# A change to a kernel

A Trainium2 kernel in Tile. Each change is traced through the code before it is run; then its result is given, and at the end why.

## The inputs

From the reference program:

~~~python
D_MODEL = 1024
BATCH = 1
SEQ = 256
DEPTH = 2
GRID_W = 64
CTX_LEN = 256
N_HEADS = 8
N_KV_HEADS = 2
HEAD_DIM = 128
Q_PER_KV = N_HEADS // N_KV_HEADS
ROPE_THETA = 10000.0
Q_BLOCK = 128
GLA_HEADS = 4
GLA_DK = D_MODEL // 2 // GLA_HEADS
GLA_DV = D_MODEL // GLA_HEADS
GLA_RANK = 16
GLA_TAU = 16.0
GLA_CHUNK = 64
CONV_CH = D_MODEL
CONV_WIDTH = 31
D_FF = -(-8 * D_MODEL // (3 * 256)) * 256
ALPHA = (2.0 * DEPTH) ** 0.25
BETA = (8.0 * DEPTH) ** -0.25
NORM_EPS = 1e-6
ATT_Q = N_HEADS * HEAD_DIM
ATT_KV = N_KV_HEADS * HEAD_DIM
GLA_K = GLA_HEADS * GLA_DK
GLA_V = GLA_HEADS * GLA_DV
N_BRANCH = 3
MEM_SPLITS = (ATT_KV, ATT_KV, GLA_K, GLA_V, 2 * GLA_RANK)
REST_SPLITS = (ATT_Q, GLA_K, GLA_V, 2 * CONV_CH, N_BRANCH * D_MODEL)
MEM_COLS = sum(MEM_SPLITS)
IN_COLS = MEM_COLS + sum(REST_SPLITS)
kernel_name = 'hybrid_gla_conformer_gqa_diffusion_trunk'
_drawn_inputs = setup_inputs
def setup_inputs(seed: int = 0) -> dict:
    key = jax.random.key(seed)
    ks = jax.random.split(key, 27)
    def nrm(i, shape, scale):
        return jax.random.normal(ks[i], shape, jnp.float32) * scale
    D = D_MODEL
    L = DEPTH
    return {
        'x': nrm(0, (BATCH, SEQ, D), 1.0),
        'c': nrm(1, (BATCH, D), 1.0),
        'ctx': nrm(2, (BATCH, CTX_LEN, D), 1.0),
        'c_ctx': nrm(3, (D,), 1.0),
        'w_ada': nrm(4, (L, D, 6 * D), 0.3 * D ** -0.5),
        'b_ada': nrm(5, (L, 6 * D), 0.02),
        'w_in': nrm(6, (L, D, IN_COLS), D ** -0.5),
        'q_norm': 1.0 + nrm(7, (L, HEAD_DIM), 0.02),
        'k_norm': 1.0 + nrm(8, (L, HEAD_DIM), 0.02),
        'w_att_o': nrm(9, (L, ATT_Q, D), ATT_Q ** -0.5),
        'gla_w_a2': nrm(10, (L, 2, GLA_RANK, GLA_K), GLA_RANK ** -0.5),
        'gla_b_a': nrm(11, (L, 2, GLA_K), 0.5),
        'gla_norm': 1.0 + nrm(12, (L, GLA_DV), 0.02),
        'w_gla_o': nrm(13, (L, GLA_V, D), GLA_V ** -0.5),
        'conv_w_dw': nrm(14, (L, CONV_WIDTH, 1, CONV_CH), CONV_WIDTH ** -0.5),
        'conv_b_dw': nrm(15, (L, CONV_CH), 0.02),
        'conv_ln_g': 1.0 + nrm(16, (L, CONV_CH), 0.02),
        'conv_ln_b': nrm(17, (L, CONV_CH), 0.02),
        'w_conv_o': nrm(18, (L, CONV_CH, D), CONV_CH ** -0.5),
        'w_out': nrm(19, (L, D, D), BETA * D ** -0.5),
        'ln1_g': 1.0 + nrm(20, (L, D), 0.02),
        'ln1_b': nrm(21, (L, D), 0.02),
        'w_ff_gate': nrm(22, (L, D, D_FF), D ** -0.5),
        'w_ff_up': nrm(23, (L, D, D_FF), D ** -0.5),
        'w_ff_down': nrm(24, (L, D_FF, D), BETA * D_FF ** -0.5),
        'ln2_g': 1.0 + nrm(25, (L, D), 0.02),
        'ln2_b': nrm(26, (L, D), 0.02),
    }
def setup_inputs(seed=0):
    import zlib
    import numpy as np
    out = dict(_drawn_inputs(seed))
    spreads = {}
    factors = {'ctx': 8.0,
     'c_ctx': 8.0,
     'b_ada': 6.691,
     'q_norm': 8.0,
     'k_norm': 8.0,
     'w_att_o': 7.242,
     'gla_w_a2': 8.0,
     'gla_b_a': 8.0,
     'gla_norm': 28.108,
     'conv_b_dw': 8.0,
     'conv_ln_g': 29.324,
     'conv_ln_b': 28.357}
    for name, (base, spread) in spreads.items():
        noise = np.random.default_rng([zlib.crc32(name.encode()), seed]).standard_normal(out[name].shape)
        drawn = base * np.exp(spread * noise) if base else spread * noise
        out[name] = jnp.asarray(drawn.astype(out[name].dtype))
    for name, factor in factors.items():
        out[name] = (out[name] * factor).astype(out[name].dtype)
    return out
~~~

## The kernel

This version passes the check below. Parts that the changes do not touch are left out, as marked.

~~~python
import math
import numpy as np
import concourse.bacc as bacc
import concourse.bass as bass
import concourse.tile as tile
from concourse import mybir
from concourse.bass_utils import run_bass_kernel_spmd
from concourse.masks import make_identity
# ... lines 9 to 14 stand in the diff
DEPTH = 2
D = 1024
KC = 8
# ... lines 18 to 20 left out
CW = 31
DFF = 2816
FC = DFF // 128
# ... lines 24 to 30 stand in the diff
FM_KG, FM_QG, FM_R, FM_GA, FM_GG, FM_GATE = 0, 4, 8, 16, 24, 32
C_TAP, C_CB, C_CG, C_CBETA, C_BA, C_GN, C_QN, C_KN, NCOL = 0, 248, 256, 264, 272, 280, 282, 283, 284
# ... lines 33 to 44 stand in the diff
        return f"{s}_{self.n}"
    def T(self, tag, shape, dt=F32, name=None):
        return self.pool.tile(shape, dt, tag=tag, bufs=self.BUFS[tag], name=self.nm(name or tag))
    def PS(self, tag, shape=(128, 512)):
# ... lines 49 to 68 stand in the diff
            nc.gpsimd.tensor_scalar(out=t[:, :n], in0=in_, scalar1=mul, scalar2=add, op0=ALU.mult, op1=ALU.add)
        nc.gpsimd.tensor_tensor(out=out, in0=t[:, :n], in1=self.mhalf.to_broadcast([128, n]), op=ALU.pow)
    def split(self, hi, lo, src, eng=None):
        nc = self.nc
        nc.scalar.activation(out=hi, in_=src, func=AF.Copy)
        (eng or nc.vector).tensor_tensor(out=lo, in0=src, in1=hi.bitcast(F32), op=ALU.subtract)
    def wload(self, src, n=1024):
        nc, tc = self.nc, self.tc
        with tc.high_priority(offset=3000):
            raw = self.T("raw", [128, 1024])
            nc.sync.dma_start(out=raw[:, :n], in_=src)
            hi = self.T("whi", [128, 1024], F32R)
# ... lines 81 to 89 stand in the diff
    def fm(self, src, ps, mov, m=128):
        hi, lo = self.wload(src, KC * m)
        for k in range(KC):
            s = slice(k * m, (k + 1) * m)
            self.mm3(ps, (hi[:, s], lo[:, s]), mov[k], k == 0, k == KC - 1)
    def tm(self, srcs, stat, tiles, ncol=512, pss=None):
        pss = [self.PS("mm") for _ in tiles]
        nk = 2 * len(srcs)
        for j, src in enumerate(srcs):
            hi, lo = self.wload(src, 2 * ncol)
            for i, t in enumerate(tiles):
                for kk in range(2):
# ... lines 102 to 108 stand in the diff
                    mm(o, xl, hi[:, s], start=False, stop=(k == nk - 1))
            self.step()
        return pss
    def consts(self):
        nc, I, cp = self.nc, self.I, self.cpool
# ... lines 114 to 116 left out
        self.ident = C("ident", [128, 128])
# ... lines 118 to 129 left out
        nc, I = self.nc, self.I
# ... lines 131 to 133 left out
    def layer_consts(self, l):
        nc, I = self.nc, self.I
        cols = self.cpool.tile([128, NCOL], F32, tag="cols", bufs=1, name=self.nm("cols"))
        nc.sync.dma_start(out=cols, in_=I["cols"][l])
        half = self.T("half", [128, NCOL])
        nc.vector.tensor_scalar(out=half, in0=cols, scalar1=0.5, scalar2=None, op0=ALU.mult)
# ... lines 140 to 157 stand in the diff
    def ada_gen(self, l, r, res):
        nc, I = self.nc, self.I
        ps = self.PS("mm")
        for k in range(KC):
            for hf in range(2):
                raw = self.T("raw", [128, 1024])
                c0 = r * 2048 + hf * 1024
                nc.sync.dma_start(out=raw, in_=I["w_ada"][l, k * 128:(k + 1) * 128, c0:c0 + 1024])
                for g in range(2):
                    gg = 2 * hf + g
# ... lines 168 to 176 stand in the diff
            nc.tensor.transpose(tr[:, t, :], m[:, t * 128:(t + 1) * 128], self.ident)
        mc = self.T("mc", [128, 32], name="modcol")
# ... lines 179 to 182 left out
        if r == 0:
            for s in range(2):
                nc.vector.tensor_scalar(out=mc[:, s * 16 + 8:s * 16 + 16], in0=mc[:, s * 16 + 8:s * 16 + 16],
                                        scalar1=1.0, scalar2=None, op0=ALU.add)
        if r == 2:
# ... lines 188 to 203 stand in the diff
        nc.vector.bn_aggr(out=mv, in_=st)
        rs = self.T("sm", [128, 1])
        self.rstd(rs, mv[:, 1:2], None, EPS, 1)
        return mv, rs
    def modulate(self, xn, s, shc, scc, h, col):
        nc = self.nc
        for k2 in range(0, KC, 2):
# ... lines 211 to 215 left out
            for kk in range(2):
# ... lines 217 to 222 left out
                nc.vector.tensor_scalar(out=t, in0=tr[:, kk, :], scalar1=scc[:, k:k + 1], scalar2=shc[:, k:k + 1],
                                        op0=ALU.mult, op1=ALU.add)
                nc.vector.tensor_tensor(out=lo[:, a], in0=t, in1=hi[:, a].bitcast(F32), op=ALU.subtract)
# ... lines 226 to 234 stand in the diff
        nc.scalar.activation(out=self.v[:, t, :], in_=ps[:, 256:512], func=AF.Copy)
        kn = self.T("h1", [128, 2, 128], name="kn")
# ... lines 237 to 272 stand in the diff
            nc.tensor.transpose(tr[:, h, :], qr[:, h, :], self.ident)
        qT = self.T("qt", [128, 4, 128], name="qT")
        nc.scalar.activation(out=qT, in_=tr, func=AF.Copy, scale=1.0 if rope else self.col[:, C_QN:C_QN + 1])
        self.qT[(t, n)] = (qT, sc)
    def attend(self, st, n, oa, ntok):
        nc = self.nc
        ko = 0 if st == 0 else 256
        nk = 512 - ko
# ... lines 281 to 287 stand in the diff
                ps = self.PS("sd")
                nc.tensor.matmul(ps[:, :nk], qT[:, hh, :], self.kT[:, n, ko:512], start=True, stop=True)
                mx = self.T("sm", [128, 1])
                nc.vector.tensor_reduce(out=mx, in_=ps[:, :nk], op=ALU.max, axis=AX.X)
# ... lines 292 to 298 stand in the diff
                ri = self.T("sm", [128, 1])
                nc.vector.reciprocal(out=ri, in_=sm)
                nc.vector.tensor_scalar(out=P[:, :nk], in0=P[:, :nk], scalar1=ri, scalar2=None, op0=ALU.mult)
# ... lines 302 to 326 stand in the diff
                nc.vector.tensor_scalar(out=sums[s][:, d, 0:256], in0=ps[:, s * 256:(s + 1) * 256], scalar1=b,
                                        scalar2=0.0, op0=ALU.add, op1=ALU.min)
# ... lines 329 to 339 left out
    def gla_head(self, h, kq, vg, og, last):
# ... lines 341 to 344 left out
        X, at = {}, {}
        order = (1, 0)
# ... lines 347 to 399 left out
        S = {}
        for s in order:
            need = [(0, 0), (1, 1)] if s == 0 else [(0, 0), (0, 1), (1, 1), (1, 0)]
# ... lines 403 to 409 stand in the diff
                before[(0, 0)], before[(1, 1)] = S[0], S[1]
            for r in range(len(need) // 2):
                up = self.PS("sd", (128, 2, 256))
                for d in range(2):
# ... lines 414 to 420 stand in the diff
                    else:
                        e = E[s][:, d, NSUM - 2 + c:NSUM - 1 + c]
# ... lines 423 to 456 left out
    def conv_gen(self, ys, grp, ntok, hl):
        nc = self.nc
        cpg = 512 // ntok
        y = ys[grp]
        for ci in range(cpg):
            k = grp * cpg + ci
            tap = lambda t: self.hcol[:, C_TAP + k * CW + t:C_TAP + k * CW + t + 1]
            cb = self.col[:, C_CB + k:C_CB + k + 1]
# ... lines 465 to 481 stand in the diff
                nc.gpsimd.tensor_tensor(out=self.csum_v(ntok), in0=self.csum_v(ntok), in1=yv, op=ALU.add)
            yield
    def csum_v(self, ntok):
        return self.csum.rearrange("p (s t) -> p s t", t=256)[:, :ntok // 256, :]
    def conv_fin(self, ys, ntok, hl):
        nc = self.nc
        cpg = 512 // ntok
        ng = KC // cpg
        pm = self.PS("sd")
# ... lines 491 to 503 stand in the diff
                nc.gpsimd.tensor_copy(av, sq)
            else:
# ... lines 506 to 509 left out
        for t in range(nt):
            nc.tensor.matmul(pv[:, t:t + 1], acc[:, t * 128:(t + 1) * 128], self.onecol, start=True, stop=True)
        var = self.T("sm", [128, 4])
# ... lines 513 to 519 stand in the diff
        pr = self.PS("sd")
        for t in range(nt):
# ... lines 522 to 563 stand in the diff
                                    op0=ALU.subtract, op1=ALU.mult)
            nc.vector.tensor_tensor(out=u[n], in0=u[n], in1=ln[0][:, a], op=ALU.mult)
            nc.vector.tensor_tensor(out=u[n], in0=u[n], in1=ln[1][:, a], op=ALU.add)
            nc.sync.dma_start(out=xdst[t][:, a], in_=u[n])
            if nxt is not None:
                nc.vector.bn_stats(out=st[:, n, :], in_=u[n])
# ... lines 570 to 602 stand in the diff
            mv, rs = self.stats(st)
            for n in range(2):
                nc.vector.tensor_scalar(out=x[n], in0=x[n], scalar1=mv[:, 0:1], scalar2=rs, op0=ALU.subtract,
                                        op1=ALU.mult)
            xn[t] = x
            if t == 1:
# ... lines 609 to 614 stand in the diff
        mgd = [tc.dram_tile([8, 128, 512], F32, name=f"mgd{i}") for i in range(2 * DEPTH)]
        xsrc = I["x"]
# ... lines 617 to 619 left out
    def layer(self, l, xn, mod, x0, x1, x2, mgd):
        nc, tc, I = self.nc, self.tc, self.I
        last = l == DEPTH - 1
        tiles = [0, 1] if last else [0, 1, 2, 3]
        ntok = 128 * len(tiles)
        cpg = 512 // ntok
        ng = KC // cpg
# ... lines 627 to 629 left out
        def step(n=1):
            if ada:
                try:
                    next(ada[0])
                except StopIteration:
                    ada.pop(0)
            self.step(n)
        def movs(units):
# ... lines 638 to 655 stand in the diff
        stat = lambda t, k: (h[k][0][:, t * 128:(t + 1) * 128], h[k][1][:, t * 128:(t + 1) * 128])
# ... lines 657 to 676 stand in the diff
        for t in range(4):
            self.k_proc(t, pss[t], t < 2)
        pg = self.PS("mm")
# ... lines 680 to 700 stand in the diff
            self.fm(I["wfm"][l, FM_KG + hd], ps, h)
            for s in range(2):
                nc.scalar.activation(out=kq[s][:, 0, :], in_=ps[:, s * 256:(s + 1) * 256], func=AF.Copy)
            step()
            ps = self.PS("mm")
            self.fm(I["wfm"][l, FM_QG + hd], ps[:, :ntok], hx)
            for s in range(ntok // 256):
# ... lines 708 to 714 stand in the diff
                    o = pss[t][:, :256]
                    for kk in range(4):
                        k = 4 * j + kk
                        s = slice(kk * 256, (kk + 1) * 256)
                        xh, xl = stat(t, k)
                        mm(o, xh, hi[:, s], start=(k == 0), stop=False)
                        mm(o, xh, lo[:, s], start=False, stop=False)
                        mm(o, xl, hi[:, s], start=False, stop=(k == KC - 1))
                step()
# ... lines 724 to 747 stand in the diff
                if i < 2:
                    nc.sync.dma_start(out=mgd[i][g], in_=p)
                else:
                    hi, lo = pair()
                    self.split(hi, lo, p)
                    out.append((hi, lo))
            return out
# ... lines 755 to 769 stand in the diff
        finish([fin])
        branch(1, hl_cv, 2, None)
# ... lines 772 to 778 stand in the diff
        finish(heads)
        while ada:
            step()
# ... lines 782 to 788 stand in the diff
            hi, lo = pair()
            self.split(hi, lo, th)
            ogs.append((hi, lo))
        mg = branch(2, ogs, 1, sg)
        def tok(units):
            def f(t, k):
# ... lines 795 to 807 stand in the diff
        mov = movs(h2)
# ... lines 809 to 837 stand in the diff
    row = (t // 64).astype(np.float32)
# ... lines 839 to 842 left out
    ce = np.repeat(c, 2, axis=1)
    se = np.stack([s, -s], axis=-1).reshape(256, 128)
    cs = np.stack([ce, se], axis=1).reshape(2, 128, 2, 128)
# ... lines 846 to 851 left out
def pack(x, c, ctx, c_ctx, w_ada, b_ada, w_in, q_norm, k_norm, w_att_o, gla_w_a2, gla_b_a, gla_norm, w_gla_o,
         conv_w_dw, conv_b_dw, conv_ln_g, conv_ln_b, w_conv_o, w_out, ln1_g, ln1_b, w_ff_gate, w_ff_up, w_ff_down,
         ln2_g, ln2_b):
    L = DEPTH
# ... lines 856 to 870 left out
    w2 = np.zeros((L, 4, 32, 2, 128), np.float32)
# ... lines 872 to 889 left out
def kernel(**inputs):
    arrays = pack(**{k: np.asarray(v) for k, v in inputs.items()})
    nc = bacc.Bacc("TRN2", target_bir_lowering=False, num_devices=1)
    I = {k: nc.dram_tensor("in_" + k, a.shape, mybir.dt.from_np(a.dtype), kind="ExternalInput").ap()
         for k, a in arrays.items()}
    O = {"out": nc.dram_tensor("out_x", (2, 128, D), F32, kind="ExternalOutput").ap()}
    with tile.TileContext(nc) as tc:
        with tc.tile_pool(name="cp", bufs=1) as cpool, tc.tile_pool(name="sb", bufs=1) as pool, \
                tc.tile_pool(name="ps", bufs=1, space=bass.MemoryType.PSUM) as psum:
# ... lines 899 to 901 left out
~~~

## The check

Each version is built for the chip and then run in the instruction-level simulator with its race detector on. The run must end, and the outputs must be finite and agree with the reference within bounds. A version can fail by a data race, a semaphore race, a deadlock, NaN or inf, wrong values, a read of memory that it has not written, or a refusal by the build. The simulator fills memory that was never written with NaN and refuses most reads of bytes that still belong to an earlier tile. Tile gives a tile its slot at its first write; tiles of one tag take their slots in the order in which the code first writes them, while other ready work may be reordered; a deadlock over slots is found when the kernel is built. The race detector takes semaphore waits and drains, with what follows from them, as order. Queue order serves between TensorE's matmuls and transposes, except in the row-tile case below; on another engine it does not order a compute instruction's write after an earlier compute instruction's read, whatever the distance. It also counts as data races, when nothing orders them, two engines on one PSUM bank and 32-partition quadrant, reads included; two matmuls from different row tiles of one tiling mode into one bank and quadrant; and two Pool instructions in which different Q7 cores both read or both write the same 16 partitions, the cores being counted from each operand's start partition. A wait on an engine's compute instruction covers its earlier compute instructions. Most reads of SBUF or PSUM bytes last written under another tensor's name are refused, padding included.

## Change 1, to the kernel above

~~~diff
--- before.py
+++ after.py
@@ -9,6 +9,7 @@
 F32 = mybir.dt.float32
 F32R = mybir.dt.float32r
 U8 = mybir.dt.uint8
+BF16 = mybir.dt.bfloat16
 AF = mybir.ActivationFunctionType
 ALU = mybir.AluOpType
 AX = mybir.AxisListType
@@ -24,7 +25,8 @@
 ALPHA = (2.0 * DEPTH) ** 0.25
 EPS = 1e-6
 QSCALE = 128 ** -0.5
-CONV_LAG = (1000, 1000)
+CONV_LAG = (2500, 2500)
+NX_GLU, NX_FF = 2, 3
 LEVELS = (1, 2, 4, 8, 16, 32, 64)
 OFF = {1: 0, 2: 256, 4: 384, 8: 448, 16: 480, 32: 496, 64: 504, 128: 508}
 NSUM = 510
@@ -33,12 +35,16 @@
 def cap(t, off, dims):
     a = t[:]
     return bass.AP(tensor=a.tensor, offset=a.offset + off, ap=[list(a.ap[0])] + [list(d) for d in dims])
+def win(y, sel, off):
+    return cap(y, sel.start * 271 + off, [[271, sel.stop - sel.start], [1, 256]])
 class Trunk:
-    BUFS = dict(hl=32, y=8, qt=8, kv=2, g=8, raw=3, whi=3, wlo=2, t2=6, h1=7, t4=4, sm=18, mod=2, mc=4, half=1, w2=1, cacc=1)
+    BUFS = dict(hl=32, y=8, qt=8, kv=2, g=6, raw=3, whi=3, wlo=2, t4=4, tA=3, tB=5, pt=2, S=4, h1=4, sm=32, st=6,
+                mc=3, half=1, cacc=1, jk=1)
     def __init__(self, nc, tc, I, O, pool, psum, cpool):
         self.nc, self.tc, self.I, self.O = nc, tc, I, O
         self.pool, self.psum, self.cpool = pool, psum, cpool
         self.n = 0
+        self.fenced = self.lastmm = None
         self.bg = []
     def nm(self, s):
         self.n += 1
@@ -49,20 +55,14 @@
         return self.psum.tile(list(shape), F32, tag=tag, bufs=dict(mm=4, tr=2, sd=2)[tag], name=self.nm(tag))
     def step(self, n=1):
         for _ in range(n):
-            if not self.bg:
-                return
-            g = self.bg.pop(0)
-            try:
-                next(g)
-                self.bg.insert(0, g)
-            except StopIteration:
-                pass
-    def drain(self, until=None):
-        while self.bg and (until is None or until in self.bg):
-            self.step()
+            for g in self.bg[:2]:
+                try:
+                    next(g)
+                except StopIteration:
+                    self.bg.remove(g)
     def rstd(self, out, in_, mul, add, n):
         nc = self.nc
-        t = self.T("sm", [128, 8])
+        t = self.T("sm", [128, 4])
         if mul is None:
             nc.gpsimd.tensor_scalar(out=t[:, :n], in0=in_, scalar1=add, scalar2=None, op0=ALU.add)
         else:
@@ -81,9 +81,18 @@
             lo = self.T("wlo", [128, 1024], F32R)
             self.split(hi[:, :n], lo[:, :n], raw[:, :n])
         return hi, lo
+    def mm(self, *a, **k):
+        i = self.nc.tensor.matmul(*a, **k)
+        if self.fenced is not None:
+            self.tc.add_manual_dep(i.ins, self.fenced, mybir.DependencyInfo(
+                mybir.DependencyClass.NoSync, mybir.DependencyReason.DATA), reason="order")
+            self.fenced = None
+        self.lastmm = i.ins.name
+    def fence(self):
+        self.fenced = self.lastmm
     def mm3(self, ps, w, xs, first, last):
         (wh, wl), (xh, xl) = w, xs
-        mm = self.nc.tensor.matmul
+        mm = self.mm
         mm(ps, wh, xh, start=first, stop=False)
         mm(ps, wh, xl, start=False, stop=False)
         mm(ps, wl, xh, start=False, stop=last)
@@ -102,7 +111,7 @@
                     k = 2 * j + kk
                     s = slice(kk * ncol, (kk + 1) * ncol)
                     xh, xl = stat(t, k)
-                    mm = self.nc.tensor.matmul
+                    mm = self.mm
                     o = pss[i][:, :ncol]
                     mm(o, xh, hi[:, s], start=(k == 0), stop=False)
                     mm(o, xh, lo[:, s], start=False, stop=False)
@@ -140,18 +149,18 @@
         self.col, self.hcol = cols, half
         qk = self.T("h1", [128, 2, 128], name="qk")
         nc.sync.dma_start(out=qk, in_=I["qknorm"][l].unsqueeze(0).to_broadcast([128, 2, 128]))
-        cs = self.T("t2", [128, 2, 2, 128], name="cs")
+        cs = self.T("tB", [128, 2, 2, 128], name="cs")
         nc.sync.dma_start(out=cs, in_=I["cossin"])
-        self.rope = self.T("t4", [128, 2, 2, 2, 128], name="rope")
+        self.rope = [self.T("tA", [128, 2, 2, 128], name="rope") for _ in range(2)]
         for w in range(2):
             for t in range(2):
-                nc.gpsimd.tensor_tensor(out=self.rope[:, w, t], in0=cs[:, t],
+                nc.gpsimd.tensor_tensor(out=self.rope[w][:, t], in0=cs[:, t],
                                         in1=qk[:, w:w + 1, :].to_broadcast([128, 2, 128]), op=ALU.mult)
     def silu_c(self):
         nc = self.nc
-        c = self.T("t2", [128, KC, 32])
+        c = self.T("tB", [128, KC, 32])
         nc.sync.dma_start(out=c, in_=self.I["cc"])
-        t = self.T("t2", [128, KC, 32])
+        t = self.T("tB", [128, KC, 32])
         nc.scalar.activation(out=t, in_=c, func=AF.Tanh, scale=0.5)
         nc.vector.tensor_scalar(out=t, in0=t, scalar1=0.5, scalar2=0.5, op0=ALU.mult, op1=ALU.add)
         nc.vector.tensor_tensor(out=self.sc, in0=t, in1=c, op=ALU.mult)
@@ -168,9 +177,9 @@
                     nc.tensor.matmul(ps[32 * gg:32 * gg + 32, :], self.sc[:, k, :], raw[:, g * 512:(g + 1) * 512],
                                      start=(k == 0), stop=(k == KC - 1))
             yield
-        b = self.T("t2", [128, 512])
+        b = self.T("tB", [128, 512])
         nc.sync.dma_start(out=b, in_=I["b_ada"][l, r])
-        m = self.T("mod", [128, 512])
+        m = self.T("tB", [128, 512])
         nc.vector.tensor_tensor(out=m, in0=ps, in1=b, op=ALU.add)
         tr = self.PS("tr", (128, 4, 128))
         for t in range(4):
@@ -188,16 +197,13 @@
             for s in range(2):
                 nc.vector.tensor_scalar(out=mc[:, s * 16:s * 16 + 8], in0=mc[:, s * 16:s * 16 + 8],
                                         scalar1=1.0, scalar2=None, op0=ALU.add)
-        res[(l, r)] = (m, mc)
+        if r:
+            for s in range(2):
+                for n in range(2):
+                    row = 32 * (n + 2 * (r - 1)) + 16 * s
+                    nc.sync.dma_start(out=self.grow[2 * l + r - 1][s:s + 1, n * 512:(n + 1) * 512], in_=m[row:row + 1, :])
+        res[(l, r)] = mc
         yield
-    def brow(self, m, s, g, tag):
-        nc = self.nc
-        row = 32 * g + 16 * s
-        ps = self.PS("sd")
-        nc.tensor.matmul(ps, self.ident[:, row:row + 1].to_broadcast([128, 128]), m, start=True, stop=True)
-        o = self.T(tag, [128, 512], name="brow")
-        nc.scalar.activation(out=o, in_=ps, func=AF.Copy)
-        return o
     def stats(self, st):
         nc = self.nc
         mv = self.T("sm", [128, 2])
@@ -226,9 +232,9 @@
     def k_proc(self, t, ps, rope):
         nc = self.nc
         ss = self.T("sm", [128, 2])
-        jk = self.T("h1", [128, 256], name="junk")
         for v in range(2):
-            nc.scalar.activation(out=jk[:, v * 128:(v + 1) * 128], in_=ps[:, v * 128:(v + 1) * 128], func=AF.Square,
+            jk = self.T("jk", [128, 128], BF16)
+            nc.scalar.activation(out=jk, in_=ps[:, v * 128:(v + 1) * 128], func=AF.Square,
                                  accum_out=ss[:, v:v + 1])
         rk = self.T("sm", [128, 2])
         self.rstd(rk, ss, 1.0 / HD, EPS, 2)
@@ -237,36 +243,34 @@
         nc.vector.tensor_tensor(out=kn, in0=ps[:, :256].rearrange("p (v d) -> p v d", v=2),
                                 in1=rk.unsqueeze(2).to_broadcast([128, 2, 128]), op=ALU.mult)
         if rope:
-            kn = self.roped(kn, self.rope[:, 1, t], 2, nc.gpsimd)
+            kr = self.T("h1", [128, 2, 128], name="kr")
+            self.roped(kn, kr, self.rope[1][:, t], 2, nc.gpsimd)
+            kn = kr
         tr = self.PS("tr", (128, 2, 128))
         for v in range(2):
             nc.tensor.transpose(tr[:, v, :], kn[:, v, :], self.ident)
         nc.scalar.activation(out=self.kT[:, :, t * 128:(t + 1) * 128], in_=tr, func=AF.Copy,
                              scale=1.0 if rope else self.col[:, C_KN:C_KN + 1])
-    def roped(self, x, ce, n, eng):
-        c = self.T("t2" if n > 2 else "h1", [128, n, 128], name="ropec")
-        s = self.T("t2" if n > 2 else "h1", [128, n, 128], name="ropes")
-        eng.tensor_tensor(out=c, in0=x, in1=ce[:, 0:1, :].to_broadcast([128, n, 128]), op=ALU.mult)
-        eng.tensor_tensor(out=s, in0=x, in1=ce[:, 1:2, :].to_broadcast([128, n, 128]), op=ALU.mult)
-        sw = s.rearrange("p n (i two) -> p n i two", two=2)
+    def roped(self, x, c, tab, n, eng):
+        eng.tensor_tensor(out=c, in0=x, in1=tab[:, 0:1, :].to_broadcast([128, n, 128]), op=ALU.mult)
+        eng.tensor_tensor(out=x, in0=x, in1=tab[:, 1:2, :].to_broadcast([128, n, 128]), op=ALU.mult)
+        sw = x.rearrange("p n (i two) -> p n i two", two=2)
         cw = c.rearrange("p n (i two) -> p n i two", two=2)
-        eng.tensor_tensor(out=cw[:, :, :, 0], in0=cw[:, :, :, 0], in1=sw[:, :, :, 1], op=ALU.add)
-        eng.tensor_tensor(out=cw[:, :, :, 1], in0=cw[:, :, :, 1], in1=sw[:, :, :, 0], op=ALU.add)
-        return c
+        eng.tensor_tensor(out=cw, in0=cw, in1=sw[:, :, :, ::-1], op=ALU.add)
     def q_proc(self, t, n, ps, rope):
         nc = self.nc
         ss = self.T("sm", [128, 4])
-        jk = self.T("t2", [128, 512], name="junk")
         for h in range(4):
-            nc.scalar.activation(out=jk[:, h * 128:(h + 1) * 128], in_=ps[:, h * 128:(h + 1) * 128], func=AF.Square,
+            jk = self.T("jk", [128, 128], BF16)
+            nc.scalar.activation(out=jk, in_=ps[:, h * 128:(h + 1) * 128], func=AF.Square,
                                  accum_out=ss[:, h:h + 1])
         sc = self.cpool.tile([128, 4], F32, tag="qsc", bufs=16, name=self.nm("qsc"))
         self.rstd(sc, ss, None, HD * EPS, 4)
         pv = ps.rearrange("p (h d) -> p h d", h=4)
+        qr = self.T("tB", [128, 4, 128], name="qr")
         if rope:
-            qr = self.roped(pv, self.rope[:, 0, t], 4, nc.vector)
+            self.roped(pv, qr, self.rope[0][:, t], 4, nc.vector)
         else:
-            qr = self.T("t2", [128, 4, 128], name="qr")
             nc.scalar.activation(out=qr, in_=pv, func=AF.Copy)
         tr = self.PS("tr", (128, 4, 128))
         for h in range(4):
@@ -281,7 +285,6 @@
         nkc = nk // 128
         for hh in range(4):
             h = 4 * n + hh
-            pt = self.T("t4", [128, 4, 2, 128], name="pt")
             for tt in range(2):
                 t = 2 * st + tt
                 qT, sc = self.qT[(t, n)]
@@ -292,7 +295,7 @@
                 nb = self.T("sm", [128, 1])
                 nc.vector.scalar_tensor_tensor(out=nb, in0=mx, scalar=-1.0, in1=sc[:, hh:hh + 1],
                                                op0=ALU.mult, op1=ALU.mult)
-                P = self.T("t2", [128, 512], name="P")
+                P = self.T("tA", [128, 512], name="P")
                 sm = self.T("sm", [128, 1])
                 nc.scalar.activation(out=P[:, :nk], in_=ps[:, :nk], func=AF.Exp, scale=sc[:, hh:hh + 1], bias=nb,
                                      accum_out=sm)
@@ -302,25 +305,26 @@
                 tr = self.PS("tr", (128, 4, 128))
                 for c in range(nkc):
                     nc.tensor.transpose(tr[:, c, :], P[:, c * 128:(c + 1) * 128], self.ident)
-                nc.scalar.activation(out=pt[:, :nkc, tt, :], in_=tr[:, :nkc, :], func=AF.Copy)
-            po = self.PS("sd")
-            for c in range(nkc):
-                nc.tensor.matmul(po[:, :256], self.v[:, ko // 128 + c, n * 128:(n + 1) * 128],
-                                 pt[:, c].rearrange("p t q -> p (t q)"), start=(c == 0), stop=(c == nkc - 1))
-            cpg = 512 // ntok
-            hi, lo = oa[h // cpg]
-            a = slice((h % cpg) * 256 + st * 256, (h % cpg) * 256 + st * 256 + 256)
-            self.split(hi[:, a], lo[:, a], po[:, :256])
+                pt = self.T("pt", [128, 4, 128], name="pt")
+                nc.scalar.activation(out=pt[:, :nkc], in_=tr[:, :nkc, :], func=AF.Copy)
+                po = self.PS("sd", (128, 128))
+                for c in range(nkc):
+                    nc.tensor.matmul(po, self.v[:, ko // 128 + c, n * 128:(n + 1) * 128],
+                                     pt[:, c, :], start=(c == 0), stop=(c == nkc - 1))
+                cpg = 512 // ntok
+                hi, lo = oa[h // cpg]
+                a = (h % cpg) * 256 + t * 128
+                self.split(hi[:, a:a + 128], lo[:, a:a + 128], po)
             yield
     def gla_prep(self, h):
         nc = self.nc
         ea = self.T("t4", [128, 2, 512], name="ea")
         sums = [self.T("t4", [128, 2, NSUM], name="sums") for _ in range(2)]
-        w2 = self.T("w2", [32, 2, 128])
-        nc.sync.dma_start(out=w2, in_=self.I["w2"][self.l, h])
+        w2 = self.T("h1", [128, 2, 128], name="w2")
+        nc.sync.dma_start(out=w2[:32], in_=self.I["w2"][self.l, h])
         for d in range(2):
             ps = self.PS("sd")
-            nc.tensor.matmul(ps, w2[:, d, :], self.glrT, start=True, stop=True)
+            nc.tensor.matmul(ps, w2[:32, d, :], self.glrT, start=True, stop=True)
             b = self.col[:, C_BA + d * 4 + h:C_BA + d * 4 + h + 1]
             nc.scalar.activation(out=ea[:, d, :], in_=ps, func=AF.Abs, bias=b)
             for s in range(2):
@@ -403,7 +407,7 @@
             tr = self.PS("tr", (128, 4, 128))
             for i, (d, c) in enumerate(need):
                 nc.tensor.transpose(tr[:, i, :], X[s][:, 1 + 2 * d, c * 128:(c + 1) * 128], self.ident)
-            kt = self.T("t2", [128, 4, 128], name="kt")
+            kt = self.T("tB", [128, 4, 128], name="kt")
             nc.scalar.activation(out=kt[:, :len(need)], in_=tr[:, :len(need)], func=AF.Copy)
             before = {}
             if s == 0:
@@ -414,7 +418,7 @@
                     i = r if d == 0 else len(need) // 2 + r
                     c = need[i][1]
                     nc.tensor.matmul(up[:, d, :], kt[:, i, :], vg[s][:, c, :], start=True, stop=True)
-                    new = self.T("h1", [128, 256], name="S")
+                    new = self.T("S", [128, 256], name="S")
                     old = before.get((d, c))
                     if old is None:
                         nc.scalar.activation(out=new, in_=up[:, d, :], func=AF.Copy)
@@ -465,17 +469,16 @@
             sel = slice(0, 2) if cpg == 1 else slice(ci, ci + 1)
             n = 2 if cpg == 1 else 1
             acc = self.T("cacc", [128, n, 256], name="acc")
-            nc.vector.tensor_scalar(out=acc, in0=y[:, sel, 0:256], scalar1=tap(0), scalar2=cb,
+            nc.vector.tensor_scalar(out=acc, in0=win(y, sel, 0), scalar1=tap(0), scalar2=cb,
                                     op0=ALU.mult, op1=ALU.add)
             order = [t for t in range(1, CW) if t != 15] + [15]
             for i, t in enumerate(order):
-                out = y[:, sel, 15:271] if t == 15 else acc
-                nc.vector.scalar_tensor_tensor(out=out, in0=y[:, sel, t:t + 256], scalar=tap(t), in1=acc,
+                out = win(y, sel, 15) if t == 15 else acc
+                nc.vector.scalar_tensor_tensor(out=out, in0=win(y, sel, t), scalar=tap(t), in1=acc,
                                                op0=ALU.mult, op1=ALU.add)
                 if i % 8 == 7:
                     yield
-            yc = y[:, sel, 15:271]
-            yv = yc
+            yv = win(y, sel, 15)
             if k == 0:
                 nc.gpsimd.tensor_copy(self.csum_v(ntok), yv)
             else:
@@ -491,13 +494,13 @@
         nc.tensor.matmul(pm[:, :ntok], self.onesD, self.csum[:, :ntok], start=True, stop=True)
         nt = ntok // 128
         pv = self.PS("sd")
-        acc = self.T("t2", [128, 512], name="sqsum")
+        acc = self.csum
         for g in range(ng):
-            yv = ys[g][:, :, 15:271]
+            yv = win(ys[g], slice(0, 2), 15)
             mean = pm.rearrange("p (s t) -> p s t", t=256) if cpg == 1 else \
                 pm[:, :256].unsqueeze(1).to_broadcast([128, 2, 256])
             nc.vector.tensor_tensor(out=yv, in0=yv, in1=mean, op=ALU.subtract)
-            sq = self.T("t2", [128, 2, 256], name="sq")
+            sq = self.T("tB", [128, 2, 256], name="sq")
             nc.scalar.activation(out=sq, in_=yv, func=AF.Square)
             av = acc.rearrange("p (s t) -> p s t", t=256)
             if g == 0:
@@ -513,7 +516,7 @@
         nc.vector.tensor_copy(var[:, :nt], pv[:, :nt])
         rs = self.T("sm", [128, 4])
         self.rstd(rs[:, :nt], var[:, :nt], None, EPS, nt)
-        dg = self.T("t2", [128, 4, 128], name="dg")
+        dg = self.T("tB", [128, 4, 128], name="dg")
         for t in range(nt):
             nc.vector.tensor_scalar(out=dg[:, t, :], in0=self.ident, scalar1=rs[:, t:t + 1], scalar2=float(D),
                                     op0=ALU.mult, op1=ALU.mult)
@@ -522,42 +525,41 @@
             nc.tensor.matmul(pr[:, t * 128:(t + 1) * 128], self.onesD, dg[:, t, :], start=True, stop=True)
         yield
         for g in range(ng):
-            yv = ys[g][:, :, 15:271]
+            yv = win(ys[g], slice(0, 2), 15)
             r = pr.rearrange("p (s t) -> p s t", t=256) if cpg == 1 else \
                 pr[:, :256].unsqueeze(1).to_broadcast([128, 2, 256])
             nc.vector.tensor_tensor(out=yv, in0=yv, in1=r, op=ALU.mult)
-            u = self.T("t2", [128, 2, 256], name="u")
-            for ci in range(cpg):
-                k = g * cpg + ci
-                sel = slice(0, 2) if cpg == 1 else slice(ci, ci + 1)
-                nc.scalar.activation(out=u[:, sel], in_=yv[:, sel], func=AF.Identity,
-                                     scale=self.hcol[:, C_CG + k:C_CG + k + 1],
-                                     bias=self.hcol[:, C_CBETA + k:C_CBETA + k + 1])
-            th = self.T("t2", [128, 2, 256], name="th")
-            nc.scalar.activation(out=th, in_=u, func=AF.Tanh)
-            nc.vector.scalar_tensor_tensor(out=u, in0=th, scalar=1.0, in1=u, op0=ALU.add, op1=ALU.mult)
+            th = self.T("tA", [128, 2, 256], name="th")
+            for out, func in ((th, AF.Tanh), (yv, AF.Identity)):
+                for ci in range(cpg):
+                    k = g * cpg + ci
+                    sel = slice(0, 2) if cpg == 1 else slice(ci, ci + 1)
+                    nc.scalar.activation(out=out[:, sel], in_=yv[:, sel], func=func,
+                                         scale=self.hcol[:, C_CG + k:C_CG + k + 1],
+                                         bias=self.hcol[:, C_CBETA + k:C_CBETA + k + 1])
+            nc.vector.scalar_tensor_tensor(out=yv, in0=th, scalar=1.0, in1=yv, op0=ALU.add, op1=ALU.mult)
             hi = self.T("hl", [128, 512], F32R, name="cvh")
             lo = self.T("hl", [128, 512], F32R, name="cvl")
-            self.split(hi, lo, u.rearrange("p s t -> p (s t)"))
+            self.split(hi.rearrange("p (s t) -> p s t", t=256), lo.rearrange("p (s t) -> p s t", t=256), yv)
             hl.append((hi, lo))
             yield
     def post_load(self, t, xsrc):
         u = [self.T("hl", [128, 512], name="u") for _ in range(2)]
         for n in range(2):
             self.nc.sync.dma_start(out=u[n], in_=xsrc[t][:, n * 512:(n + 1) * 512])
-        return u, self.T("sm", [128, 2, 6])
+        return u, self.T("st", [128, 2, 6])
     def post_a(self, us, n, ps, fs, gate):
         nc = self.nc
         u, st = us
-        t1 = self.T("t2", [128, 512], name="pt1")
-        nc.vector.scalar_tensor_tensor(out=t1, in0=ps, scalar=fs, in1=gate[n], op0=ALU.mult, op1=ALU.mult)
+        t1 = self.T("tB", [128, 512], name="pt1")
+        nc.vector.scalar_tensor_tensor(out=t1, in0=ps, scalar=fs, in1=gate[:, n * 512:(n + 1) * 512], op0=ALU.mult, op1=ALU.mult)
         nc.vector.scalar_tensor_tensor(out=u[n], in0=u[n], scalar=ALPHA, in1=t1, op0=ALU.mult, op1=ALU.add)
         nc.vector.bn_stats(out=st[:, n, :], in_=u[n])
     def post_b(self, t, us, ln, xdst, nxt):
         nc = self.nc
         u, st = us
         mv, rs = self.stats(st)
-        st = self.T("sm", [128, 2, 6])
+        st = self.T("st", [128, 2, 6])
         for n in range(2):
             a = slice(n * 512, (n + 1) * 512)
             nc.vector.tensor_scalar(out=u[n], in0=u[n], scalar1=mv[:, 0:1], scalar2=rs,
@@ -570,33 +572,39 @@
         if nxt is None:
             return
         mv, rs = self.stats(st)
-        xn = [self.T("t2", [128, 512], name="xn") for _ in range(2)]
+        xn = [self.T("tB", [128, 512], name="xn") for _ in range(2)]
         for n in range(2):
             nc.vector.tensor_scalar(out=xn[n], in0=u[n], scalar1=mv[:, 0:1], scalar2=rs,
                                     op0=ALU.subtract, op1=ALU.mult)
         nxt[t] = xn
-    def out_phase(self, srcs, stat, tiles, fs, m, grp, l, lni, xsrc, xdst, nxt):
+    def out_phase(self, srcs, stat, tiles, fs, l, lni, xsrc, xdst, nxt):
         nc, I = self.nc, self.I
-        gate = {s: [self.brow(m, s, grp + n, "t2") for n in range(2)] for s in range(len(tiles) // 2)}
+        gate = []
+        for s in range(len(tiles) // 2):
+            b = self.T("t4", [128, 1024], name="gate")
+            nc.sync.dma_start(out=b, in_=self.grow[2 * l + lni][s:s + 1, :].to_broadcast([128, 1024]))
+            gate.append(b)
         ln = []
         for i in range(2):
             b = self.T("t4", [128, 1024], name="lnb")
             nc.sync.dma_start(out=b, in_=I["lnrows"][l, 2 * lni + i].unsqueeze(0).to_broadcast([128, 1024]))
             ln.append(b)
-        us = {t: self.post_load(t, xsrc) for t in tiles}
-        for n in range(2):
-            pss = self.tm(srcs[n], stat, tiles)
-            for i, t in enumerate(tiles):
-                self.post_a(us[t], n, pss[i], fs, gate[t // 2])
-                if n == 1:
-                    self.post_b(t, us[t], ln, xdst, nxt)
+        for st in range(len(tiles) // 2):
+            ts = tiles[2 * st:2 * st + 2]
+            us = {t: self.post_load(t, xsrc) for t in ts}
+            for n in range(2):
+                pss = self.tm(srcs[n], stat, ts)
+                for i, t in enumerate(ts):
+                    self.post_a(us[t], n, pss[i], fs, gate[st])
+                    if n == 1:
+                        self.post_b(t, us[t], ln, xdst, nxt)
     def run(self):
         nc, tc, I, O = self.nc, self.tc, self.I, self.O
         self.consts()
         xn = {}
         for t in range(4):
             x = [self.T("hl", [128, 512], name="x0") for _ in range(2)]
-            st = self.T("sm", [128, 2, 6])
+            st = self.T("st", [128, 2, 6])
             for n in range(2):
                 nc.sync.dma_start(out=x[n], in_=I["x"][t][:, n * 512:(n + 1) * 512])
                 nc.vector.bn_stats(out=st[:, n, :], in_=x[n])
@@ -609,6 +617,7 @@
                 self.silu_c()
                 self.load_consts()
         mod = {}
+        self.grow = [tc.dram_tile([2, 1024], F32, name=f"grow{i}") for i in range(2 * DEPTH)]
         for _ in self.ada_gen(0, 0, mod):
             pass
         res = [tc.dram_tile([4, 128, 1024], F32, name=f"res{i}") for i in range(2 * DEPTH - 1)] + [O["out"]]
@@ -638,18 +647,34 @@
             return [(units[k // cpg][0][:, (k % cpg) * ntok:(k % cpg + 1) * ntok],
                      units[k // cpg][1][:, (k % cpg) * ntok:(k % cpg + 1) * ntok])
                     for k in range(len(units) * cpg)]
-        def group(src, g, mov, n=1):
+        def group(src, g, mov, sl=None):
             ps = self.PS("mm")
             for ci in range(cpg):
-                self.fm(src(g * cpg + ci), ps[:, ci * ntok:(ci + 1) * ntok], mov)
-                step(n)
+                if sl is None:
+                    self.fm(src(g * cpg + ci), ps[:, ci * ntok:(ci + 1) * ntok], mov)
+                else:
+                    self.fm(src(g * cpg + ci), ps[:, sl], [(a[:, sl], b[:, sl]) for a, b in mov])
+                step()
             return ps
+        def staged(first, total, prep, body):
+            if last:
+                prep(0)
+                for g in range(total):
+                    body(g, slice(0, 512), None)
+                return
+            for st in range(2):
+                prep(st)
+                for g in range(first):
+                    sl = slice(st * 256, st * 256 + 256)
+                    body(g, sl, sl)
+            for g in range(first, total):
+                body(g, slice(0, 512), None)
         def pair(tag="hl"):
             return self.T(tag, [128, 512], F32R, name="hi"), self.T(tag, [128, 512], F32R, name="lo")
         wfm = lambda base: (lambda c: I["wfm"][l, base + c])
         h = [pair() for _ in range(KC)]
-        _, mc = mod.pop((l, 0))
-        for s in range(2):
+        mc = mod.pop((l, 0))
+        def prep1(s):
             self.modulate([xn.pop(2 * s), xn.pop(2 * s + 1)], s, mc[:, s * 16:s * 16 + 8],
                           mc[:, s * 16 + 8:s * 16 + 16], lambda k: h[k], lambda k: s * 256)
         hx = [(a[:, :ntok], b[:, :ntok]) for a, b in h]
@@ -657,20 +682,26 @@
         ys = []
         hl_cv = []
         self.csum = self.cpool.tile([128, 512], F32, tag="csum", bufs=1, name=self.nm("csum"))
-        for g in range(ng):
-            pg = group(wfm(FM_GG), g, hx)
-            th = self.T("t2", [128, 2, 256], name="gth")
-            nc.scalar.activation(out=th, in_=pg.rearrange("p (s t) -> p s t", t=256), func=AF.Tanh, scale=0.5)
-            pa = group(wfm(FM_GA), g, hx)
-            y = self.T("y", [128, 2, 286], name="y")
-            nc.gpsimd.memset(y[:, :, 0:15], 0.0)
-            nc.gpsimd.memset(y[:, :, 271:286], 0.0)
-            nc.vector.scalar_tensor_tensor(out=y[:, :, 15:271], in0=th, scalar=1.0,
-                                           in1=pa.rearrange("p (s t) -> p s t", t=256), op0=ALU.add, op1=ALU.mult)
-            ys.append(y)
-            with tc.high_priority(offset=-CONV_LAG[l]):
-                for _ in self.conv_gen(ys, g, ntok, hl_cv):
-                    pass
+        def glu(g, sl, only):
+            pg = group(wfm(FM_GG), g, hx, only)
+            ss = slice(sl.start // 256, sl.stop // 256)
+            v = lambda t: t.rearrange("p (s t) -> p s t", t=256)[:, ss, :]
+            th = self.T("tA", [128, 512], name="gth")
+            nc.scalar.activation(out=th[:, sl], in_=pg[:, sl], func=AF.Tanh, scale=0.5)
+            pa = group(wfm(FM_GA), g, hx, only)
+            if len(ys) <= g:
+                y = self.T("y", [128, 557], name="y")
+                nc.gpsimd.memset(cap(y, 0, [[271, 3], [1, 15]]), 0.0)
+                ys.append(y)
+            nc.vector.scalar_tensor_tensor(out=win(ys[g], ss, 15), in0=v(th), scalar=1.0, in1=v(pa),
+                                           op0=ALU.add, op1=ALU.mult)
+            if sl.stop == 512:
+                with tc.high_priority(offset=-CONV_LAG[l]):
+                    for _ in self.conv_gen(ys, g, ntok, hl_cv):
+                        pass
+        staged(NX_GLU, ng, prep1, glu)
+        if last:
+            prep1(1)
         self.kT = self.T("kv", [128, 2, 512], name="kT")
         self.v = self.T("kv", [128, 4, 256], name="v")
         pss = self.tm([I["wkv"][l, j] for j in range(4)], stat, [0, 1, 2, 3])
@@ -680,21 +711,10 @@
         self.fm(I["wglr"][l], pg[:32, :], h, m=32)
         self.glrT = self.cpool.tile([32, 512], F32, tag="glrT", bufs=1, name=self.nm("glrT"))
         nc.scalar.activation(out=self.glrT, in_=pg[:32, :], func=AF.Copy)
-        self.qT = {}
-        oa = [pair() for _ in range(ng)]
-        attn = []
-        for n in range(2):
-            pss = self.tm([I["wq"][l, n, j] for j in range(4)], stat, tiles)
-            for i, t in enumerate(tiles):
-                self.q_proc(t, n, pss[i], t < 2)
-            for st in range(ntok // 256):
-                a = self.attend(st, n, oa, ntok)
-                self.bg.insert(len(attn), a)
-                attn.append(a)
-            attn = [a for a in attn if a in self.bg]
         og = [self.T("qt", [128, 512], name="og") for _ in range(ng)]
         heads = []
         def gla_in(hd):
+            self.fence()
             kq = [self.T("g", [128, 2, 256], name="kq") for s in range(2)]
             vg = [self.T("g", [128, 2, 256], name="vg") for s in range(2)]
             ps = self.PS("mm")
@@ -708,7 +728,7 @@
                 nc.scalar.activation(out=kq[s][:, 1, :], in_=ps[:, s * 256:(s + 1) * 256], func=AF.Copy, scale=QSCALE)
             step()
             pss = [self.PS("mm") for _ in range(4)]
-            mm = nc.tensor.matmul
+            mm = self.mm
             for j in range(2):
                 hi, lo = self.wload(I["wvg"][l, hd, j])
                 for t in range(4):
@@ -724,24 +744,37 @@
             for t in range(4):
                 nc.scalar.activation(out=vg[t // 2][:, t % 2, :], in_=pss[t][:, :256], func=AF.Copy)
             g = self.gla_head(hd, kq, vg, og, last)
-            pos = len([a for a in attn + heads if a in self.bg])
-            self.bg.insert(pos, g)
+            self.bg.append(g)
             heads.append(g)
-        def branch(i, src, wy, gates):
+        attn = []
+        gla_in(0)
+        self.qT = {}
+        oa = [pair() for _ in range(ng)]
+        for n in range(2):
+            pss = self.tm([I["wq"][l, n, j] for j in range(4)], stat, tiles)
+            for i, t in enumerate(tiles):
+                self.q_proc(t, n, pss[i], t < 2)
+            for st in range(ntok // 256):
+                a = self.attend(st, n, oa, ntok)
+                self.bg.append(a)
+                attn.append(a)
+        def branch(i, src, wy, gates, mid=None):
             mov = movs(src)
             out = []
             for g in range(ng):
+                if mid and g == ng // 2:
+                    mid()
                 if gates is None:
                     pg = group(wfm(FM_GATE + 8 * (0, 2, 1)[i]), g, hx)
-                    th = self.T("t2", [128, 512], name="tg")
+                    th = self.T("tA", [128, 512], name="tg")
                     nc.scalar.activation(out=th, in_=pg, func=AF.Tanh, scale=0.5)
                 else:
                     th = gates[g]
                 if i:
-                    old = self.T("t2", [128, 512], name="mgold")
+                    old = self.T("pt", [128, 512], name="mgold")
                     nc.sync.dma_start(out=old, in_=mgd[i - 1][g])
                 py = group(lambda c: I["wbr"][l, wy, c], g, mov)
-                p = self.T("t2", [128, 512], name="mgp")
+                p = self.T("tB", [128, 512], name="mgp")
                 nc.vector.scalar_tensor_tensor(out=p, in0=th, scalar=1.0, in1=py, op0=ALU.add, op1=ALU.mult)
                 if i:
                     nc.gpsimd.tensor_tensor(out=p, in0=p, in1=old, op=ALU.add)
@@ -755,15 +788,15 @@
         def finish(gens):
             while any(g in self.bg for g in gens):
                 self.step()
-        gla_in(0)
         gla_in(1)
         finish(attn)
         ada.append(self.ada_gen(l, 1, mod))
         fin = self.conv_fin(ys, ntok, hl_cv)
         self.bg.append(fin)
-        branch(0, oa, 0, None)
-        finish(heads[:1])
-        gla_in(2)
+        def mid():
+            finish(heads[:1])
+            gla_in(2)
+        branch(0, oa, 0, None, mid)
         finish(heads[:2])
         gla_in(3)
         ada.append(self.ada_gen(l, 2, mod))
@@ -772,7 +805,7 @@
         sg = []
         for g in range(ng):
             pg = group(wfm(FM_GATE + 8), g, hx)
-            th = self.T("y", [128, 2, 286], name="sg")
+            th = self.T("y", [128, 557], name="sg")
             tv = cap(th, 0, [[1, 512]])
             nc.scalar.activation(out=tv, in_=pg, func=AF.Tanh, scale=0.5)
             sg.append(tv)
@@ -782,7 +815,7 @@
         ogs = []
         for g in range(ng):
             pr = group(wfm(FM_R), g, hx)
-            th = self.T("t2", [128, 512], name="rth")
+            th = self.T("tA", [128, 512], name="rth")
             nc.scalar.activation(out=th, in_=pr, func=AF.Tanh, scale=0.5)
             nc.vector.scalar_tensor_tensor(out=th, in0=th, scalar=1.0, in1=pr, op0=ALU.add, op1=ALU.mult)
             nc.vector.tensor_tensor(out=th, in0=th, in1=og[g], op=ALU.mult)
@@ -795,13 +828,12 @@
                 o = (k % cpg) * ntok + t * 128
                 return units[k // cpg][0][:, o:o + 128], units[k // cpg][1][:, o:o + 128]
             return f
-        m, mc = mod.pop((l, 1))
-        m2, mc2 = mod.pop((l, 2))
+        mc, mc2 = mod.pop((l, 1)), mod.pop((l, 2))
         xm = {}
-        self.out_phase([[I["wout"][l, n, j] for j in range(4)] for n in range(2)], tok(mg), tiles, 0.5, m, 0, l, 0,
+        self.out_phase([[I["wout"][l, n, j] for j in range(4)] for n in range(2)], tok(mg), tiles, 0.5, l, 0,
                        x0, x1, xm)
         h2 = [pair() for _ in range(ng)]
-        for s in range(ntok // 256):
+        def prep2(s):
             self.modulate([xm.pop(2 * s), xm.pop(2 * s + 1)], s, mc[:, s * 16 + 8:s * 16 + 16],
                           mc2[:, s * 16:s * 16 + 8], lambda k: h2[k // cpg],
                           lambda k: (k % cpg) * ntok + s * 256)
@@ -809,29 +841,35 @@
         if not last:
             ada.append(self.ada_gen(l + 1, 0, mod))
         act = []
-        for g in range(FC // cpg):
-            pg = group(lambda c: I["wff"][l, 0, c], g, mov)
-            th = self.T("t2", [128, 512], name="fth")
-            nc.scalar.activation(out=th, in_=pg, func=AF.Tanh, scale=0.5)
-            nc.vector.scalar_tensor_tensor(out=th, in0=th, scalar=1.0, in1=pg, op0=ALU.add, op1=ALU.mult)
-            pu = group(lambda c: I["wff"][l, 1, c], g, mov)
-            nc.vector.tensor_tensor(out=th, in0=th, in1=pu, op=ALU.mult)
-            if g < 8:
-                hi, lo = pair("hl")
-            elif g < 12:
-                hi, lo = (cap(x, 0, [[1, 512]]) for x in (self.T("y", [128, 2, 286], F32R), self.T("y", [128, 2, 286], F32R)))
-            elif g < 16:
-                hi, lo = pair("qt")
-            elif g < 18:
-                x = self.T("kv", [128, 2, 512], F32R)
-                hi, lo = x[:, 0, :], x[:, 1, :]
-            else:
-                hi, lo = pair("g")
-            self.split(hi, lo, th)
-            act.append((hi, lo))
+        def ffn(g, sl, only):
+            pg = group(lambda c: I["wff"][l, 0, c], g, mov, only)
+            th = self.T("tA", [128, 512], name="fth")
+            nc.scalar.activation(out=th[:, sl], in_=pg[:, sl], func=AF.Tanh, scale=0.5)
+            nc.vector.scalar_tensor_tensor(out=th[:, sl], in0=th[:, sl], scalar=1.0, in1=pg[:, sl], op0=ALU.add,
+                                           op1=ALU.mult)
+            pu = group(lambda c: I["wff"][l, 1, c], g, mov, only)
+            nc.vector.tensor_tensor(out=th[:, sl], in0=th[:, sl], in1=pu[:, sl], op=ALU.mult)
+            if len(act) <= g:
+                if g < 8:
+                    act.append(pair("hl"))
+                elif g < 12:
+                    act.append(tuple(cap(self.T("y", [128, 557], F32R), 0, [[1, 512]]) for _ in range(2)))
+                elif g < 16:
+                    act.append(pair("qt"))
+                elif g < 18:
+                    x = self.T("kv", [128, 2, 512], F32R)
+                    act.append((x[:, 0, :], x[:, 1, :]))
+                elif g < 21:
+                    act.append(pair("g"))
+                else:
+                    x = self.T("t4", [128, 2, 512], F32R)
+                    act.append((x[:, 0, :], x[:, 1, :]))
+            hi, lo = act[g]
+            self.split(hi[:, sl], lo[:, sl], th[:, sl])
+        staged(NX_FF, FC // cpg, prep2, ffn)
         while ada:
             step()
-        self.out_phase([[I["wdown"][l, n, j] for j in range(FC // 2)] for n in range(2)], tok(act), tiles, 0.5, m2, 2,
+        self.out_phase([[I["wdown"][l, n, j] for j in range(FC // 2)] for n in range(2)], tok(act), tiles, 0.5,
                        l, 1, x1, x2, None if last else xn)
 def rope_tables():
     t = np.arange(256)
~~~

### Trace

1. The diff, in order.
 - Constants: BF16, CONV_LAG 2500, NX_GLU=2, NX_FF=3.
 - `win` addresses `y` as [128,557] with period 271.
 - BUFS: t2, mod and w2 go; tA=3, tB=5, pt=2, S=4, st=6 and jk=1 come; g goes 8 to 6, h1 7 to 4, sm 18 to 32, mc 4 to 3; t4 stays 4.
 - `step` advances `bg[:2]`; `mm`/`fence` add a NoSync edge.
 - Rope is two tA tiles; scratch moves to tB; gate rows go through the DRAM tiles `grow`.
 - k_proc and q_proc: bf16 `jk`, and an in-place `roped`.
 - attend works per tile; gla takes w2 from h1 and S from its own tag.
 - conv uses `win`; conv_fin reuses `csum` and works in `yv`.
 - out_phase: gate tiles in t4, loop per stream; glu and ffn are staged.
 - gla_in(0) moves earlier; `mid`; ffn's last `act` tile goes to t4.

2. `win` bounds. The memset `cap(y, 0, [[271, 3], [1, 15]])` clears 0-14, 271-285 and 542-556. The data windows at offset 15 cover 15-270 and 286-541. Tap 30 of s=1 reads 301 to 556, the last column of 557. Tap 15 is written last, in place, with the same window as source. Every byte read has a writer under the name `y`.

3. `roped` for q. `x` is `pv`, a PSUM view. DVE writes fp32 there with one PSUM and one SBUF input, and the last add has `c` in SBUF and `sw` in PSUM. The Trainium skill allows one PSUM tensor input and 4-byte writes. The pairing `sw[:, :, :, ::-1]` gives c0+s1 and c1+s0, as the removed two lines did. For k, both inputs are in SBUF on Pool from partition 0, so the cores split identically.

4. `jk` in bf16. `accum_out=ss` is F32, and the skill says the accumulator adds the fp32 results, so rounding stays in a tile nobody reads.

5. `csum` as accumulator. Could the copy of `sq` land before `pm` has read it? `sq` depends on `yv` less `mean`, and `mean` is `pm`, the product of that very matmul. That orders it.

6. Does conv_fin block on hl in layer 0? h takes 16 and oa 16, all 32, so `cvh` waits for branch 0's reads of oa. The holders it keeps meanwhile: `th` is freed by the scalar_tensor_tensor, and `pr` by the in-place multiplies, none of which needs hl. Only the split waits.

7. g=6. gla_in writes two kq and two vg, so the next head's vg needs a slot from the previous head. The lines of gla_head that read kq are left out, as are the tags of X and E, so whether interleaved heads fit in t4 cannot be settled there.

8. xn in tB=5, layer 0, first out_phase. xm of tiles 0 and 1 hold four; pt1 rotates in the fifth. xm2's second half waits for prep2(0), which the scheduler may bring forward. prep2(0) writes h2 in hl; mg's 16 slots are freed once st=1, n=1 matmuls finish, and those need only earlier post_a's. Afterwards xm2 (2), pt1 and xm3 (2) make five. It fits exactly.

9. t4 in that first out_phase: two gates and two `lnb` make four of four. No `act` tile exists yet, so all load.

10. t4 in layer 0's second out_phase. There ntok=512, cpg=1, and FC=2816/128=22, so `staged(NX_FF, FC // cpg, prep2, ffn)` runs g=0..21. Bands: g<8 hl, 8-11 y, 12-15 qt, 16-17 kv, 18-20 g (six tiles, matching g=6), and g=21 takes `x = self.T("t4", [128, 2, 512], F32R)`. That tile is act[21], read as k=21 at j=10, the last source of every `tm`, for st=0 and st=1 and both n. It lives until the final matmuls of st=1, n=1.
 The out_phase then writes gate0, gate1, ln0 and ln1 in t4, in that order. Slots: act[21], gate0, gate1, ln0. ln1 is the fifth on four slots.

11. Can any of the four be released before ln1 is loaded?
 - ln0: its last reader is post_b of tile 3, whose next line needs ln1 only for later work, but the chain for tile 0 must finish too; see tB below.
 - gate0: its readers are the four post_a of st=0, the last being tile 1 at n=1. The code writes tB in this order: pt1(t0,n0), pt1(t1,n0), pt1(t0,n1), then post_b(0) with xn0a and xn0b, then pt1(t1,n1). Layer 0 passes `nxt=xn`, so xn exists. xn0 is computed from `mv, rs = self.stats(st)` over u after `in1=ln[1][:, a], op=ALU.add`, so it needs ln1. Tiles of one tag are first written in code order, so pt1(t1,n1) waits for xn0b, which waits for ln1, which waits for gate0, which waits for pt1(t1,n1). A cycle.
 - gate1: read by the post_a of st=1, whose pt1 tiles come still later in tB order. Blocked.
 - act[21]: needs both products of st=1, n=1. PSUM mm has four slots. Tile 1's n=1 result stays, as its post_a is blocked; st=1, n=0 holds two, their post_a blocked likewise. One is left, and n=1 needs two, so tile 3's matmuls never start and act[21] is not released.

12. Could ln0 come free? Its reader in post_b(1) needs post_a(t1,n1), already blocked. So no holder of t4 is ever released. Reordering of other ready work does not help, since every release is behind tB order or mm.

13. Layer 1: cpg=2, so g runs 0..10 and never reaches the t4 band. The one gate and two ln fit; the fault is layer 0's alone.

14. Weighing. The new windows, the PSUM in-place rope and the `csum` reuse close. The gla interleave is undecided by left-out lines. The t4 count of five on four, with the tB order closing the circle, holds on every schedule and is met when slots are assigned at build. The forecast is a slot deadlock in layer 0's second out_phase.

Verdict before the run: it deadlocks (chance of passing: 6 in 100).

### Result

The version deadlocked.

~~~text
DeadlockException: Deadlock detected!
Tile y_2161_10374 (needed by I-10375, InstMemset from kernel.py::694) is waiting for a slot of tag 'y' of pool 'sb' (bufs=8); all of that tag's slots are held by y_1769_8288, y_1770_8289, y_1780_8358, y_1781_8359, y_1791_8428, y_1792_8429, y_1802_8498, y_1803_8499.
Tile lnb_1914_9205 (needed by I-9206, InstDMACopy from kernel.py::590) is waiting for a slot of tag 't4' of pool 'sb' (bufs=4); all of that tag's slots are held by gate_1911_9199, gate_1912_9201, lnb_1913_9203, t4_1910_9196.
Tile wlo_2066_9946 (needed by I-9948, InstTensorTensor from kernel.py::74) is waiting for a slot of tag 'wlo' of pool 'sb' (bufs=2); all of that tag's slots are held by wlo_2060_9910, wlo_2063_9928.
Tile mm_2057_9906 (needed by I-9919, InstMatmult from kernel.py::85) is waiting for a slot of tag 'mm' of pool 'ps' (bufs=4); all of that tag's slots are held by mm_1959_9426, mm_2019_9697, mm_2020_9698, mm_2056_9905.
Tile whi_2068_9963 (needed by I-9965, InstActivation from kernel.py::73) is waiting for a slot of tag 'whi' of pool 'sb' (bufs=3); all of that tag's slots are held by whi_2059_9909, whi_2062_9927, whi_2065_9945.
Tile raw_2073_9997 (needed by I-9998, InstDMACopy from kernel.py::79) is waiting for a slot of tag 'raw' of pool 'sb' (bufs=3); all of that tag's slots are held by raw_2064_9943, raw_2067_9961, raw_2070_9979.
If the tiles on a line above must be live at the same time, raise bufs= for their tag or give some of them another tag.
  line 934, in kernel: with tile.TileContext(nc) as tc:
~~~

## Trying a fix

Steps 10 and 11 found this: `lnb_1914_9205` lacks a `t4` slot behind `t4_1910_9196`, `gate_1911_9199`, `gate_1912_9201` and `lnb_1913_9203`. Act[21] can live elsewhere; the two `pt` slots, idle after branch 2 and 512 columns each, hold its pair without more space.

~~~diff
--- before.py
+++ after.py
@@ -863,6 +863,5 @@
                     act.append(pair("g"))
                 else:
-                    x = self.T("t4", [128, 2, 512], F32R)
-                    act.append((x[:, 0, :], x[:, 1, :]))
+                    act.append(pair("pt"))
             hi, lo = act[g]
             self.split(hi[:, sl], lo[:, sl], th[:, sl])
~~~

In layer 0's second out_phase `t4` then holds two gates and two `lnb`, four on four. The pair takes both `pt` slots after the last `mgold`, and layer 1's first `pt` comes after the last `tm`. With ln1 loaded, the eight `xn` tiles pass through five `tB` slots because the transposes of prep1(0) release the first four. Layer 1, hidden until now, could still deadlock or race, and its left-out lines stay unchecked. Chance of passing: 76 in 100.

The patched version passed the check.

The run confirms that the build completes and the check passes with `act[21]` in the `pt` pair; it tested one build, and the patched version was not run on a chip. The patch cures the slot fault without added order edges. It gives up the single `t4` home for `act[21]`: both `pt` slots stay taken until layer 0's last product. The forecast's release of `xn` by the transposes rests partly on `modulate` lines that are left out, so it is likely rather than shown.

## Why change 1 failed

The rule that decides the case comes from the stated Tile behaviour: a tile takes its slot at its first write, tiles of one tag do so in code order, and the number of slots is fixed by `BUFS`. A tag is therefore short when its holders' last reads depend on the tile that waits.

Before the change, `t4` held only the two `lnb` in `out_phase`. The gates were `brow` tiles in `t2`, and g=18 to 21 all used `pair("g")`, eight tiles on eight slots.

On a chip. The build stops while the instructions are being ordered, so no program exists and nothing reaches a chip.

The trace in hindsight. Steps 10 and 11 decided it: the count of five on four slots agrees with the message, and so does the `mm` count of one, two and one held with the next product waiting. The part through `tB` in step 11 is inferred, since no `tB` line is printed; an `xn` tile waiting for operands needs none. Step 7 left the interleave of the heads open on left-out lines; the patched version, which alters only the home of `act[21]`, settles that it builds. Its pass agrees with steps 2 to 6 and 8 as far as the check reaches. The trace named no second fault, and the run showed none.

To carry over. When a change puts a long-lived tile into a tag that a later phase also fills, count the tiles live there at the largest trip count, and check whether the last one waiting feeds the readers that would release the others, first-write order of other tags included.
